# Score matmuls with paired heads and half-height low-order passes, plus reordered norm2 combinations and P4/P3 epilogue in the MLP

A Trainium2 kernel in Tile, reviewed for correctness before it was run.

## The reference

~~~python
import jax, jax.numpy as jnp
from jax import lax
import numpy as np
D_MODEL = 1024
BATCH = 1
SEQ = 1024
DEPTH = 1
A_HEADS = 4
A_DK = 128
A_DV = 128
A_CHUNK = 64
A_QK_W = A_HEADS * A_DK
A_V_W = A_HEADS * A_DV
B_HEADS = 8
B_KV_GROUPS = 2
B_HPG = B_HEADS // B_KV_GROUPS
B_HEAD_DIM = 64
B_Q_W = B_HEADS * B_HEAD_DIM
B_KV_W = B_KV_GROUPS * B_HEAD_DIM
CMP_LEN = 32
CMP_STRIDE = 16
CMP_HIDDEN = 256
SEL_LEN = 64
SEL_TOPK = 16
WINDOW = 512
Q_BLOCK = 128
FORCE_SCORE = 1e4
NEG = -1e30
ROPE_THETA = 500000.0
ROT_DIM = B_HEAD_DIM // 4
D_FF = 4 * D_MODEL
EPS = 1e-6
IN_SIZES = [A_QK_W, A_QK_W, A_V_W, A_V_W,
            B_Q_W, 6 * B_KV_W, 3 * B_HEADS,
            2 * D_MODEL]
N_IN = int(sum(IN_SIZES))
SPLIT_POINTS = [int(v) for v in np.cumsum(IN_SIZES)[:-1]]
kernel_name = "hgrn2_nsa_gated_hybrid"
def rmsnorm(x, g):
    xf = x.astype(jnp.float32)
    y = xf * lax.rsqrt(jnp.mean(xf * xf, axis=-1, keepdims=True) + EPS) * g.astype(jnp.float32)
    return y.astype(x.dtype)
def masked_softmax(s, mask):
    s = jnp.where(mask, s.astype(jnp.float32), NEG)
    m = jnp.max(s, axis=-1, keepdims=True)
    p = jnp.where(mask, jnp.exp(s - m), 0.0)
    return p / jnp.maximum(jnp.sum(p, axis=-1, keepdims=True), 1e-30)
def partial_rope(t, positions):
    half = ROT_DIM // 2
    inv_freq = ROPE_THETA ** (-jnp.arange(0, ROT_DIM, 2, dtype=jnp.float32) / ROT_DIM)
    ang = positions.astype(jnp.float32)[..., None] * inv_freq
    cos = jnp.cos(ang)[:, :, None, :].astype(t.dtype)
    sin = jnp.sin(ang)[:, :, None, :].astype(t.dtype)
    t1, t2, rest = t[..., :half], t[..., half:ROT_DIM], t[..., ROT_DIM:]
    return jnp.concatenate([t1 * cos - t2 * sin, t2 * cos + t1 * sin, rest], axis=-1)
def hgrn2_mixer(q, f_pre, v, g, lb, norm_g):
    bsz, s, _ = q.shape
    n = s // A_CHUNK
    f32 = jnp.float32
    f = lb + (1.0 - lb) * jax.nn.sigmoid(f_pre.astype(f32))
    k = 1.0 - f
    def heads(t, d):
        return t.astype(f32).reshape(bsz, n, A_CHUNK, A_HEADS, d).transpose(0, 3, 1, 2, 4)
    qh, kh, vh, lfh = heads(q, A_DK), heads(k, A_DK), heads(v, A_DV), heads(jnp.log(f), A_DK)
    b = jnp.cumsum(lfh, axis=3)
    b_last = b[..., -1:, :]
    q_dec = qh * jnp.exp(b)
    k_dec = kh * jnp.exp(-b)
    causal = jnp.tril(jnp.ones((A_CHUNK, A_CHUNK), dtype=bool))
    attn = jnp.where(causal, jnp.einsum('bhnsk,bhntk->bhnst', q_dec, k_dec), 0.0)
    o_intra = jnp.einsum('bhnst,bhntv->bhnsv', attn, vh)
    kv = jnp.einsum('bhntk,bhntv->nbhkv', kh * jnp.exp(b_last - b), vh)
    decay = jnp.exp(b_last[..., 0, :]).transpose(2, 0, 1, 3)
    def step(state, inp):
        dec, kv_n = inp
        return dec[..., None] * state + kv_n, state
    s0 = jnp.zeros((bsz, A_HEADS, A_DK, A_DV), f32)
    _, s_start = lax.scan(step, s0, (decay, kv))
    o_inter = jnp.einsum('bhnsk,nbhkv->bhnsv', q_dec, s_start)
    o = (o_intra + o_inter).transpose(0, 2, 3, 1, 4).reshape(bsz, s, A_HEADS, A_DV)
    o = rmsnorm(o, norm_g) * jax.nn.silu(g.astype(f32).reshape(bsz, s, A_HEADS, A_DV))
    return o.reshape(bsz, s, A_V_W).astype(q.dtype)
def nsa_mixer(q, kc_tok, vc_tok, ks, vs, kw, vw, gate_pre, positions,
              pe_k, pe_v, w1_k, w2_k, w1_v, w2_v):
    bsz, s, _ = q.shape
    G, HPG, HD = B_KV_GROUPS, B_HPG, B_HEAD_DIM
    def kvh(t):
        return t.reshape(bsz, s, G, HD)
    q = partial_rope(q.reshape(bsz, s, B_HEADS, HD), positions)
    kc_tok = partial_rope(kvh(kc_tok), positions)
    vc_tok = kvh(vc_tok)
    ks = partial_rope(kvh(ks), positions)
    kw = partial_rope(kvh(kw), positions)
    n_cmp = (s - CMP_LEN) // CMP_STRIDE + 1
    blk_idx = np.arange(n_cmp)[:, None] * CMP_STRIDE + np.arange(CMP_LEN)[None, :]
    def compress(tok, pe, w1, w2):
        blocks = tok[:, blk_idx] + pe[None, None, :, None, :]
        flat = blocks.transpose(0, 1, 3, 2, 4).reshape(bsz, n_cmp, G, CMP_LEN * HD)
        return (jax.nn.gelu(flat @ w1) @ w2).transpose(0, 2, 1, 3)
    kc = compress(kc_tok, pe_k, w1_k, w2_k)
    vc = compress(vc_tok, pe_v, w1_v, w2_v)
    cmp_end = jnp.asarray(blk_idx[:, -1], jnp.int32)
    n_slc = s // SEL_LEN
    cs = np.arange(n_cmp)[:, None] * CMP_STRIDE
    ss = np.arange(n_slc)[None, :] * SEL_LEN
    overlap = np.clip(np.minimum(cs + CMP_LEN, ss + SEL_LEN) - np.maximum(cs, ss), 0, None) / CMP_LEN
    overlap = jnp.asarray(overlap, jnp.float32)
    n_top = min(SEL_TOPK, n_slc)
    qg = q.reshape(bsz, s, G, HPG, HD).transpose(0, 2, 3, 1, 4) * (HD ** -0.5)
    ks_g = ks.transpose(0, 2, 1, 3)
    vs_g = kvh(vs).transpose(0, 2, 1, 3)
    pad = ((0, 0), (0, 0), (WINDOW, 0), (0, 0))
    kw_pad = jnp.pad(kw.transpose(0, 2, 1, 3), pad)
    vw_pad = jnp.pad(kvh(vw).transpose(0, 2, 1, 3), pad)
    gates = jax.nn.sigmoid(gate_pre.reshape(bsz, s, G, HPG, 3)).transpose(0, 2, 3, 1, 4)
    bi = jnp.arange(bsz)[:, None, None]
    gi = jnp.arange(G)[None, :, None]
    sel_off = jnp.arange(SEL_LEN)
    jblk = jnp.arange(n_slc)
    def block_fn(blk):
        q0 = blk * Q_BLOCK
        qb = lax.dynamic_slice_in_dim(qg, q0, Q_BLOCK, axis=3)
        gb = lax.dynamic_slice_in_dim(gates, q0, Q_BLOCK, axis=3)
        t = q0 + jnp.arange(Q_BLOCK)
        p_c = masked_softmax(jnp.einsum('bghqd,bgcd->bghqc', qb, kc),
                             cmp_end[None, :] <= t[:, None])
        o_c = jnp.einsum('bghqc,bgcd->bghqd', p_c.astype(vc.dtype), vc)
        imp = jnp.einsum('bghqc,cj->bgqj', p_c, overlap)
        cur = t // SEL_LEN
        causal_blk = jblk[None, :] <= cur[:, None]
        forced = (jblk[None, :] == 0) | (jblk[None, :] == cur[:, None]) | (jblk[None, :] == cur[:, None] - 1)
        imp = jnp.where(forced & causal_blk, FORCE_SCORE, imp)
        imp = jnp.where(causal_blk, imp, NEG)
        top_val, top_idx = lax.top_k(imp, n_top)
        tok_idx = top_idx[..., None] * SEL_LEN + sel_off
        tok_ok = (top_val > 0.5 * NEG)[..., None] & (tok_idx <= t[None, None, :, None, None])
        flat_idx = tok_idx.reshape(bsz, G, Q_BLOCK * n_top * SEL_LEN)
        k_sel = ks_g[bi, gi, flat_idx].reshape(bsz, G, Q_BLOCK, n_top * SEL_LEN, HD)
        v_sel = vs_g[bi, gi, flat_idx].reshape(bsz, G, Q_BLOCK, n_top * SEL_LEN, HD)
        p_s = masked_softmax(jnp.einsum('bghqd,bgqkd->bghqk', qb, k_sel),
                             tok_ok.reshape(bsz, G, 1, Q_BLOCK, n_top * SEL_LEN))
        o_s = jnp.einsum('bghqk,bgqkd->bghqd', p_s.astype(v_sel.dtype), v_sel)
        k_w = lax.dynamic_slice_in_dim(kw_pad, q0, WINDOW + Q_BLOCK, axis=2)
        v_w = lax.dynamic_slice_in_dim(vw_pad, q0, WINDOW + Q_BLOCK, axis=2)
        s_pos = q0 - WINDOW + jnp.arange(WINDOW + Q_BLOCK)
        m_w = (s_pos[None, :] <= t[:, None]) & (s_pos[None, :] > t[:, None] - WINDOW) & (s_pos[None, :] >= 0)
        p_w = masked_softmax(jnp.einsum('bghqd,bgkd->bghqk', qb, k_w), m_w)
        o_w = jnp.einsum('bghqk,bgkd->bghqd', p_w.astype(v_w.dtype), v_w)
        return gb[..., 0:1] * o_c + gb[..., 1:2] * o_s + gb[..., 2:3] * o_w
    out = lax.map(block_fn, jnp.arange(s // Q_BLOCK))
    return out.transpose(1, 0, 4, 2, 3, 5).reshape(bsz, s, B_Q_W)
def setup_inputs(seed: int = 0) -> dict:
    key = jax.random.key(seed)
    ks = jax.random.split(key, 20)
    f32 = jnp.float32
    def nrm(k, shape, scale):
        return jax.random.normal(k, shape, f32) * scale
    L = DEPTH
    x = jax.random.normal(ks[0], (BATCH, SEQ, D_MODEL), f32)
    offsets = jax.random.randint(ks[1], (BATCH, 1), 0, 2048, dtype=jnp.int32)
    positions = (offsets + jnp.arange(SEQ, dtype=jnp.int32)[None, :]).astype(jnp.int32)
    return {
        "x": x,
        "positions": positions,
        "norm1_g": 1.0 + nrm(ks[2], (L, D_MODEL), 0.02),
        "w_in": nrm(ks[3], (L, D_MODEL, N_IN), D_MODEL ** -0.5),
        "lb_param": nrm(ks[4], (L + 1, A_QK_W), 0.1),
        "hgrn_norm_g": 1.0 + nrm(ks[5], (L, A_DV), 0.02),
        "cmp_pe_k": nrm(ks[6], (L, CMP_LEN, B_HEAD_DIM), 0.1),
        "cmp_pe_v": nrm(ks[7], (L, CMP_LEN, B_HEAD_DIM), 0.1),
        "cmp_w1_k": nrm(ks[8], (L, CMP_LEN * B_HEAD_DIM, CMP_HIDDEN), (CMP_LEN * B_HEAD_DIM) ** -0.5),
        "cmp_w2_k": nrm(ks[9], (L, CMP_HIDDEN, B_HEAD_DIM), CMP_HIDDEN ** -0.5),
        "cmp_w1_v": nrm(ks[10], (L, CMP_LEN * B_HEAD_DIM, CMP_HIDDEN), (CMP_LEN * B_HEAD_DIM) ** -0.5),
        "cmp_w2_v": nrm(ks[11], (L, CMP_HIDDEN, B_HEAD_DIM), CMP_HIDDEN ** -0.5),
        "w_br_a": nrm(ks[12], (L, A_V_W, D_MODEL), A_V_W ** -0.5),
        "w_br_b": nrm(ks[13], (L, B_Q_W, D_MODEL), B_Q_W ** -0.5),
        "w_out": nrm(ks[14], (L, D_MODEL, D_MODEL), D_MODEL ** -0.5),
        "norm2_g": 1.0 + nrm(ks[15], (L, D_MODEL), 0.02),
        "w_ff1": nrm(ks[16], (L, D_MODEL, D_FF), D_MODEL ** -0.5),
        "w_ff2": nrm(ks[17], (L, D_FF, D_MODEL), D_FF ** -0.5),
        "final_g": 1.0 + nrm(ks[18], (D_MODEL,), 0.02),
    }
def reference(x, positions, norm1_g, w_in, lb_param, hgrn_norm_g, cmp_pe_k, cmp_pe_v,
              cmp_w1_k, cmp_w2_k, cmp_w1_v, cmp_w2_v, w_br_a, w_br_b, w_out,
              norm2_g, w_ff1, w_ff2, final_g):
    lb_all = jnp.cumsum(jax.nn.softmax(lb_param.astype(jnp.float32), axis=0), axis=0)
    h = x
    for l in range(DEPTH):
        xn = rmsnorm(h, norm1_g[l])
        proj = xn @ w_in[l]
        a_q, a_f, a_i, a_g, b_q, b_kv, b_gate, m_gate = jnp.split(proj, SPLIT_POINTS, axis=-1)
        kc, vc, ks_, vs_, kw_, vw_ = jnp.split(b_kv, 6, axis=-1)
        y_a = hgrn2_mixer(a_q, a_f, a_i, a_g, lb_all[l], hgrn_norm_g[l])
        y_b = nsa_mixer(b_q, kc, vc, ks_, vs_, kw_, vw_, b_gate, positions,
                        cmp_pe_k[l], cmp_pe_v[l], cmp_w1_k[l], cmp_w2_k[l], cmp_w1_v[l], cmp_w2_v[l])
        g_a, g_b = jnp.split(jax.nn.sigmoid(m_gate), 2, axis=-1)
        merged = g_a * (y_a @ w_br_a[l]) + g_b * (y_b @ w_br_b[l])
        h = h + merged @ w_out[l]
        hn = rmsnorm(h, norm2_g[l])
        h = h + jnp.square(jax.nn.relu(hn @ w_ff1[l])) @ w_ff2[l]
    return rmsnorm(h, final_g)
_drawn_inputs = setup_inputs
def setup_inputs(seed=0):
    import zlib
    import numpy as np
    out = dict(_drawn_inputs(seed))
    spreads = {}
    factors = {'norm1_g': 3.763,
     'hgrn_norm_g': 7.164,
     'cmp_pe_k': 8.0,
     'cmp_pe_v': 23.318,
     'norm2_g': 11.029,
     'final_g': 8.482}
    for name, (base, spread) in spreads.items():
        noise = np.random.default_rng([zlib.crc32(name.encode()), seed]).standard_normal(out[name].shape)
        drawn = base * np.exp(spread * noise) if base else spread * noise
        out[name] = __import__('jax').numpy.asarray(drawn.astype(out[name].dtype))
    for name, factor in factors.items():
        out[name] = (out[name] * factor).astype(out[name].dtype)
    return out
~~~

## The kernel before

This version passed the check below.

Parts that the change does not touch are left out, as marked.

~~~python
import math
from contextlib import ExitStack
import concourse.bass as bass
import concourse.tile as tile
from concourse import mybir
from concourse._compat import with_exitstack
from concourse.masks import make_identity
F32 = mybir.dt.float32
F32R = mybir.dt.float32r
BF = mybir.dt.bfloat16
I32 = mybir.dt.int32
AF = mybir.ActivationFunctionType
OP = mybir.AluOpType
AX = mybir.AxisListType
PSUM = bass.MemoryType.PSUM
T = 1024
D = 1024
NT = T // 128
KT = D // 128
FF = 4096
EPS = 1e-6
NEG = -1e30
NH = 8
NC_ = 63
NS4 = 32
CH = 2
LAG = 3
INV_FREQ = [1.0, 0.1939227432012558, 0.03760603070259094, 0.007292664609849453,
            0.0014142135623842478, 0.00027424818836152554, 5.3182957344688475e-05,
            1.0313385246263351e-05]
C_AQ, C_AF, C_AI, C_AG, C_BQ, C_KV, C_BG, C_MG = 0, 512, 1024, 1536, 2048, 2560, 3328, 3352
def split_const(v, bits=12):
# ... lines 33 to 41 left out
    return parts
def fb(ap):
    return ap.bitcast(F32)
@with_exitstack
def tile_hybrid_block(ctx, tc, x, positions, norm1_g, w_in, lb_param, hgrn_norm_g, pe_k, pe_v,
# ... lines 47 to 49 left out
    consts = ctx.enter_context(tc.tile_pool(name="consts", bufs=1))
    act = ctx.enter_context(tc.tile_pool(name="act", bufs=1))
    sl4 = ctx.enter_context(tc.tile_pool(name="sl4", bufs=1))
    small = ctx.enter_context(tc.tile_pool(name="small", bufs=1))
    ps = ctx.enter_context(tc.tile_pool(name="ps", bufs=1, space=PSUM))
    dram = ctx.enter_context(tc.tile_pool(name="dram", bufs=1, space=bass.MemoryType.DRAM))
    upper = ctx.enter_context(ExitStack())
    attc = upper.enter_context(tc.tile_pool(name="attc", bufs=1))
    x2 = x[0]
    w_in2 = w_in[0]
    def psA(name="psA"):
        return ps.tile([128, 1024], F32, name=name, tag="A", bufs=2)
    def psB(name="psB"):
        return ps.tile([128, 512], F32, name=name, tag="B", bufs=4)
    def s4(dt=F32, name="s4"):
        return sl4.tile([128, 1024], dt, name=name, tag="s4", bufs=NS4)
    def a8(name="a8"):
        return act.tile([128, 4, 512], F32R, name=name, tag="a8", bufs=8)
# ... lines 68 to 90 left out
    def load_x(t):
        xt = s4(name="xt")
        nc.sync.dma_start(xt, x2[t * 128:(t + 1) * 128, :])
        xtiles[t] = xt
    def load_row(src):
        g = s4(name="grow")
        nc.sync.dma_start(g, src.broadcast_to([128, D]))
# ... lines 98 to 135 left out
    W = Stream(4, 2)
# ... lines 137 to 158 left out
    ZSEQ = []
# ... lines 160 to 190 left out
    ident = consts.tile([128, 128], F32)
    make_identity(nc, ident)
    mhalf = consts.tile([128, 8], F32)
    nc.vector.memset(mhalf, -0.5)
    ones = consts.tile([1, 128], F32)
# ... lines 196 to 203 left out
    def rms_scale(src, scr, n):
        st = small.tile([128, 2], F32, name="st", tag="st", bufs=6)
# ... lines 206 to 208 left out
        return st[:, 1:2]
    def transposed(src, t, dst):
        sl = slice((t % 4) * 128, (t % 4 + 1) * 128)
        for q in range(2):
# ... lines 213 to 220 left out
    XT = [[(a8("xh"), a8("xl")) for _ in range(2)] for _ in range(2)]
# ... lines 222 to 228 left out
    def gemm_T(w, o=None):
# ... lines 230 to 236 left out
        return o
    def sigmoid(dst, src, tmp):
        nc.scalar.activation(tmp, src, AF.Exp, scale=-1.0)
        nc.scalar.activation(tmp, tmp, AF.Ln, bias=1.0)
        nc.scalar.activation(dst, tmp, AF.Exp, scale=-1.0)
    Q, SG, VG = {}, {}, {}
    yaT = {}
    XN = {}
    def norm1(t):
# ... lines 246 to 248 left out
        nc.vector.scalar_tensor_tensor(XN[t], xt, rs, pgb, op0=OP.mult, op1=OP.mult)
    def vg_pair(h, tp, wvg, prologue=False):
        pv = psB("pv")
        for e in range(2):
# ... lines 253 to 270 left out
        nc.vector.tensor_copy(vg[:, :, (tp % 2) * 2:(tp % 2) * 2 + 2, :].rearrange("p i e c -> p e i c"),
                              pv.rearrange("p (e i c) -> p e i c", e=2, i=2))
    def proj_vg(h, prologue=False):
        if prologue:
            norm1(0)
# ... lines 276 to 292 left out
    hng = attc.tile([128, 128], F32)
# ... lines 294 to 300 left out
    posi = attc.tile([8, 128], I32)
    nc.sync.dma_start(posi, positions[0].rearrange("(a p) -> a p", p=128))
    posf = attc.tile([8, 128], F32)
    nc.vector.tensor_copy(posf, posi)
    cols = attc.tile([128, 72], F32)
# ... lines 306 to 315 left out
    MAGIC = 1.5 * 2.0 ** 23
    trig = attc.tile([128, 2, 8, 8], F32)
# ... lines 318 to 346 left out
    lbc = attc.tile([128, 4], F32)
    nc.vector.tensor_tensor(lbc, lbe[:, 0], lbs, op=OP.mult)
    omc = attc.tile([128, 4], F32)
    nc.vector.tensor_scalar(omc, lbc, -1.0, 1.0, op0=OP.mult, op1=OP.add)
    nomc = attc.tile([128, 4], F32)
    nc.vector.tensor_scalar(nomc, omc, -1.0, None, op0=OP.mult)
    identb = attc.tile([128, 128], BF)
# ... lines 354 to 356 left out
    diag = attc.tile([128, 128], BF)
# ... lines 358 to 360 left out
    far = attc.tile([128, 128], BF)
# ... lines 362 to 364 left out
    cmask = attc.tile([128, 8, 64], BF)
    cvalid = attc.tile([128, 64], F32)
# ... lines 367 to 374 left out
    evod = attc.tile([128, 2, 128], F32R)
# ... lines 376 to 379 left out
    scan0 = attc.tile([128, 512], F32)
    nc.gpsimd.memset(scan0, 1.0)
    nc.gpsimd.memset(scan0.rearrange("p (a c) -> p a c", a=8)[:, :, 0:1], 0.0)
    def hgrn(h):
        S = None
        st = []
        for q4 in range(2):
# ... lines 387 to 395 left out
            cc = small.tile([128, 3, 4], F32, name="cc", tag="cc", bufs=2)
# ... lines 397 to 400 left out
            ec = small.tile([128, 3, 4], F32, name="ec", tag="ec", bufs=2)
# ... lines 402 to 432 left out
            for j in range(4):
# ... lines 434 to 437 left out
                if n < 7:
# ... lines 439 to 445 left out
                    S = S2
# ... lines 447 to 454 left out
            ss = small.tile([128, 2, 4], F32, name="ss", tag="ss", bufs=2)
# ... lines 456 to 484 left out
    ma_d = dram.tile([D, T], F32, name="ma_d")
    gb_d = dram.tile([D, T], F32, name="gb_d")
    GA = {}
# ... lines 488 to 508 left out
    gat = attc.tile([128, NT, 24], F32)
    kcS = attc.tile([128, 2, 64], F32)
    vcS = attc.tile([64, 2, 2, 64], F32R)
# ... lines 512 to 537 left out
    C = Stream(2, 1)
# ... lines 539 to 633 left out
    KV, QT = {}, {}
# ... lines 635 to 652 left out
    def rope2(v, th, i, n, tmp, eng=None):
# ... lines 654 to 664 left out
        eng.tensor_tensor(b, b, c, op=OP.mult)
        eng.tensor_tensor(a, a, tb, op=OP.subtract)
        eng.tensor_tensor(b, b, ta, op=OP.add)
    KXS = {}
    def prep_kv(th):
# ... lines 670 to 673 left out
        for i in range(2):
            kv6 = kvt[i].rearrange("p t (s g d) -> p t s g d", s=4, g=2)
            for br in range(2):
                rope2(kv6[:, :, 2 * br], th, i, 2, tmp[:, (i * 2 + br) * 64:(i * 2 + br) * 64 + 64],
                      nc.gpsimd if th else nc.vector)
                hi = vS[th, br][:, 2 * i:2 * i + 2, :, 0, :]
                nc.scalar.copy(hi, kv6[:, :, 2 * br + 1])
                nc.vector.tensor_tensor(vS[th, br][:, 2 * i:2 * i + 2, :, 1, :], kv6[:, :, 2 * br + 1], fb(hi),
                                        op=OP.subtract)
                yield 1300.0
        khr = s4(F32R, name="khr").rearrange("p (a i t d) -> p a i t d", a=4, i=2, t=2)
        for br in range(2):
            for g in range(2):
                kx = KXS[th, br, g] = s4(name="kx").rearrange("p (t x e d) -> p t x e d", t=4, x=2, e=2)
                for i in range(2):
                    src = kvt[i].rearrange("p t (s g d) -> p t s g d", s=4, g=2)[:, :, 2 * br, g]
                    kd_ = kx[:, 2 * i:2 * i + 2]
                    kh_ = khr[:, br * 2 + g, i]
                    nc.scalar.copy(kh_, src)
                    nc.gpsimd.tensor_tensor(kd_[:, :, 1, 0, :], src, fb(kh_), op=OP.subtract)
                    for x_, s_ in ((0, fb(kh_)), (1, kd_[:, :, 1, 0, :])):
                        for e in range(1 if x_ else 0, 2):
                            nc.gpsimd.tensor_scalar(kd_[:, :, x_, e, :], s_, 1.0, 0.0, op0=OP.mult, op1=OP.add)
                yield 1300.0
        del KV[th]
    def prep(th):
        qt = QT[th]
        qS[th] = [a8("qS") for _ in range(2)]
        kS[th] = [a8("kS") for _ in range(2)]
        tmp = s4(name="rtmp")
        for i in range(2):
            rope2(qt[i].rearrange("p t (h d) -> p t h d", h=NH), th, i, NH, tmp[:, i * 256:256 + i * 256])
            yield 1300.0 * th
        QX = {}
        def split_q(h2):
            qx = QX[h2] = s4(F32R, name="qx").rearrange("p (h t x d) -> p h t x d", h=2, t=4, x=2)
            for i in range(2):
                src = qt[i].rearrange("p t (h d) -> p h t d", h=NH)[:, h2:h2 + 2]
                hi = qx[:, :, 2 * i:2 * i + 2, 0, :]
                nc.scalar.copy(hi, src)
                nc.vector.tensor_tensor(qx[:, :, 2 * i:2 * i + 2, 1, :], src, fb(hi), op=OP.subtract)
        for br in range(2):
            for g in range(2):
                kx = KXS.pop((th, br, g))
                for x_ in range(2):
                    pt = psB("ptk")
                    for j in range(4):
                        nc.tensor.transpose(pt[:, j * 128:(j + 1) * 128],
                                            kx[:, j, x_].rearrange("p e d -> p (e d)"), ident)
                    dst = kS[th][br][:, g * 2 + x_, :]
                    if x_:
                        nc.scalar.copy(dst, pt)
                    else:
                        nc.vector.tensor_copy(dst, pt)
                if br:
                    split_q(g * 2)
                yield 800.0
        for h2 in range(0, NH, 2):
            qx = QX.pop(h2)
            for e in range(2):
                h = h2 + e
                pt = psB("ptq")
                for j in range(4):
                    nc.tensor.transpose(pt[:, j * 128:(j + 1) * 128],
                                        fb(qx[:, e, j]).rearrange("p x d -> p (x d)"), ident)
                dst = qS[th][h // 4][:, h % 4, :]
                if h % 2:
                    nc.scalar.mul(dst, pt, 0.125)
                else:
                    nc.vector.tensor_scalar(dst, pt, 0.125, None, op0=OP.mult)
            if h2 + 4 < NH:
                split_q(h2 + 4)
            yield 800.0
        del QT[th]
# ... lines 748 to 752 left out
    PC = {}
    PP = {}
    def scores(qb, g):
        th, qj = qb // 4, qb % 4
        qsl = slice(qj * 128, (qj + 1) * 128)
        k_lo = max(0, qb - 4)
        if g == 0:
            pcm = psA("pcm")[:, :512]
            for h in range(NH):
                nc.tensor.matmul(pcm[:, h * 64:(h + 1) * 64], fb(qS[th][h // 4][:, h % 4, qsl]), kcS[:, h // 4, :],
                                 start=h == 0, stop=False)
            nc.tensor.matmul(pcm, identb, cmask[:, qb, None, :].to_broadcast([128, NH, 64]), start=False, stop=True)
            cst = small.tile([128, 3, 8], F32, name="cst", tag="cst", bufs=2)
            pcm3 = pcm.rearrange("p (h c) -> p h c", h=NH)
            nc.vector.tensor_reduce(cst[:, 0], pcm3, axis=AX.X, op=OP.max, negate=True)
            Pc = pcp.tile([128, 512], F32, name="Pc", tag="h2", bufs=2).rearrange("p (h c) -> p h c", h=NH)
            nc.vector.tensor_tensor(Pc, pcm3, cst[:, 0, :, None].to_broadcast([128, NH, 64]), op=OP.add)
            nc.scalar.activation(Pc, Pc, AF.Exp)
            if qb == 0:
                nc.vector.tensor_tensor(Pc, Pc, cvalid[:, None, :].to_broadcast([128, NH, 64]), op=OP.mult)
            nc.vector.tensor_reduce(cst[:, 1], Pc, axis=AX.X, op=OP.add)
            nc.vector.tensor_scalar(cst[:, 1], cst[:, 1], 1e-30, None, op0=OP.max)
            nc.vector.reciprocal(cst[:, 1], cst[:, 1])
            nc.vector.tensor_tensor(cst[:, 2], cst[:, 1], gat[:, qb, 0:24:3], op=OP.mult)
            nc.gpsimd.tensor_tensor(Pc, Pc, cst[:, 2, :, None].to_broadcast([128, NH, 64]), op=OP.mult)
            PC[qb] = Pc
            yield
        den = small.tile([128, 3, 8], F32, name="den", tag="den", bufs=3)
        pair = 2 if qb < 4 else 1
        for br, kb0 in ((0, 0), (1, k_lo)):
            nk = (qb + 1 - kb0) * 128
            for h0 in range(0, 4, pair):
                sc = psA("sc")
                for hh in range(h0, h0 + pair):
                    off = (hh - h0) * 512
                    for half in range(2):
                        a, e = max(kb0, half * 4), min(qb + 1, half * 4 + 4)
                        if a >= e:
                            continue
                        cs = slice(off + a * 128, off + e * 128)
                        ks = slice((a % 4) * 128, (a % 4 + e - a) * 128)
                        masks = [(k, m) for k, m in ((qb, diag), (qb - 4, far))
                                 if a <= k < e and (m is diag or br == 1)]
                        for x_ in range(2):
                            nc.tensor.matmul(sc[:, cs], qS[th][g][:, hh, qsl], kS[half][br][:, g * 2 + x_, ks],
                                             start=x_ == 0, stop=x_ == 1 and not masks)
                        for mi, (k, m) in enumerate(masks):
                            nc.tensor.matmul(sc[:, off + k * 128:off + (k + 1) * 128], identb, m, start=False,
                                             stop=mi == len(masks) - 1)
                i0 = br * 4 + h0
                sv = sc.rearrange("p (h k) -> p h k", h=pair)[:, :, kb0 * 128:(qb + 1) * 128]
                nc.vector.tensor_reduce(den[:, 2, i0:i0 + pair], sv, axis=AX.X, op=OP.max, negate=True)
                for hh in range(h0, h0 + pair):
                    i = br * 4 + hh
                    if qb < 4:
                        if br == 0:
                            PP[qb, g, 8 + hh] = s4(name="P")
                        PP[qb, g, i] = PP[qb, g, 8 + hh][:, br * 512:br * 512 + nk]
                    else:
                        PP[qb, g, i] = s4(name="P")[:, :nk]
                    nc.scalar.activation(PP[qb, g, i], sv[:, hh - h0], AF.Exp, bias=den[:, 2, i:i + 1],
                                         accum_out=den[:, 0, i:i + 1])
                if h0 + pair == 4:
                    bs = slice(br * 4, br * 4 + 4)
                    nc.vector.tensor_scalar(den[:, 1, bs], den[:, 0, bs], 1e-30, None, op0=OP.max)
                    nc.vector.reciprocal(den[:, 1, bs], den[:, 1, bs])
                    for h_ in range(4):
                        i = br * 4 + h_
                        pv_ = PP[qb, g, i]
                        nc.gpsimd.tensor_scalar(pv_, pv_, den[:, 1, i:i + 1],
                                                gat[:, qb, (g * 4 + h_) * 3 + 1 + br:(g * 4 + h_) * 3 + 2 + br],
                                                op0=OP.mult, op1=OP.mult)
                yield
    def t_step(qb, g, br, k):
        n = 63 if br == 2 else 128
        pt = psB("pT")
        k_lo = max(0, qb - 4)
        for hh in range(4):
            if br == 2:
                src = PC[qb][:, g * 4 + hh, :63]
            else:
                k_ = k if br == 0 else k - k_lo
                src = PP[qb, g, br * 4 + hh][:, k_ * 128:(k_ + 1) * 128]
            nc.tensor.transpose(pt[:n, hh * 128:(hh + 1) * 128], src, ident)
        pth = s4(F32R, name="pth").rearrange("p (x c) -> p x c", x=2)
        nc.scalar.copy(pth[:n, 0], pt[:n])
        nc.vector.tensor_tensor(pth[:n, 1], pt[:n], fb(pth[:n, 0]), op=OP.subtract)
        return pth
    def finish(qb, g, oT):
        th, qj = qb // 4, qb % 4
        qsl = slice(qj * 128, (qj + 1) * 128)
        oh = s4(F32R, name="oh").rearrange("p (x a c) -> p x a c", x=2, a=4)
        o3 = oT.rearrange("p (a c) -> p a c", a=4)
        nc.scalar.copy(oh[:, 0], o3)
        nc.vector.tensor_tensor(oh[:, 1], o3, fb(oh[:, 0]), op=OP.subtract)
        yield
        yield
        if (th, 0) not in yb:
            for g_ in range(2):
                yb[th, g_] = (s4(F32R, name="ybh").rearrange("p (a c) -> p a c", a=2),
# ... lines 853 to 855 left out
        for e in range(2):
            for x_ in range(2):
                nc.tensor.matmul(py3, evod[:, e], oh[:, x_, e:4:2, :], start=e == 0 and x_ == 0,
                                 stop=e == 1 and x_ == 1)
        hi, lo = yb[th, g]
        nc.scalar.copy(hi[:, :, qsl], py3)
        nc.vector.tensor_tensor(lo[:, :, qsl], py3, fb(hi[:, :, qsl]), op=OP.subtract)
    pcp = upper.enter_context(tc.tile_pool(name="pcp", bufs=1))
# ... lines 864 to 869 left out
    def merge(th, lag):
        ts_ = slice(th * 512, (th + 1) * 512)
        M[th] = [(a8("mh"), a8("ml")) for _ in range(2)]
        gms = []
        for ct in range(KT):
            if ct % 2 == 0:
                wb = W.get()
            cs = slice((ct % 2) * 128, (ct % 2) * 128 + 128)
            while len(gms) < min(KT, ct + 2):
                gm = s4(name="gm").rearrange("p (x c) -> p x c", x=2)
                cn = len(gms)
                nc.sync.dma_start(gm[:, 0], ma_d[cn * 128:(cn + 1) * 128, ts_])
                nc.sync.dma_start(gm[:, 1], gb_d[cn * 128:(cn + 1) * 128, ts_])
                gms.append(gm)
            gm = gms[ct]
            gms[ct] = None
            pz = psB("pz")
            for kt in range(4):
                hi, lo = yb[th, kt // 2]
                mm3(pz, (wb[0][:, kt, cs], wb[1][:, kt, cs]), (hi[:, kt % 2, :], lo[:, kt % 2, :]), kt == 0, kt == 3)
                if kt == 1:
                    yield lag
            nc.vector.tensor_tensor(gm[:, 1], gm[:, 1], pz, op=OP.mult)
            mh, ml = M[th][ct // 4][0][:, ct % 4, :], M[th][ct // 4][1][:, ct % 4, :]
            nc.vector.tensor_tensor(gm[:, 0], gm[:, 0], gm[:, 1], op=OP.add)
            nc.scalar.copy(mh, gm[:, 0])
            nc.vector.tensor_tensor(ml, gm[:, 0], fb(mh), op=OP.subtract)
            yield lag
    def attend():
        for _ in scores(0, 0):
            yield 1300.0
        nxt, n_done, n_all = scores(0, 1), 0, 4
        fin, pths, oTs = [], {}, {}
        for si in range(len(steps) + LAG):
            if si < len(steps):
                qb, g, br, k, i, n = steps[si]
                u = units.index((qb, g))
                if i == 0 and si:
                    for _ in nxt:
                        yield 1300.0
                    if u + 1 < len(units):
                        if units[u + 1] == (4, 0):
                            drain(pr)
                        if units[u + 1] == (7, 1):
                            W.stop = 10 ** 9
                            W.ensure(n_before_merge + 1, 0)
                        nb, ng = units[u + 1]
                        nxt, n_done, n_all = scores(nb, ng), 0, (4 if nb < 4 else 8) + (ng == 0)
                    else:
                        nxt = iter(())
                        W.stop, W.load, W.ahead = 10 ** 9, 1, 1
                        zb[0] = spawn(merge(0, 2600.0), 5200.0)
                pths[si] = t_step(qb, g, br, k)
                want = -(-(i + 1) * n_all // n)
                while n_done < want:
                    if next(nxt, 0) == 0:
                        break
                    n_done += 1
            j = si - LAG
            if j >= 0:
# ... lines 930 to 939 left out
                m = 63 if br == 2 else 128
                for x_ in range(2):
                    nc.tensor.matmul(oT, vv, pth[:m, x_], start=i == 0 and x_ == 0, stop=i == n - 1 and x_ == 1)
                for f in list(fin):
                    if next(f, 0) == 0:
                        fin.remove(f)
                if i == n - 1:
                    f = finish(qb, g, oTs.pop((qb, g)))
                    next(f)
                    fin.append(f)
            yield 1300.0
# ... lines 951 to 964 left out
    PP = PC = None
    W.load, W.ahead = 4, 3
    upper.close()
    mlp = ctx.enter_context(tc.tile_pool(name="mlp", bufs=1, reuse_waits="tile"))
    h_d = dram.tile([T, D], F32, name="h_d")
    XO, HN, HS1 = {}, {}, []
    class Two:
        def __init__(self, name):
# ... lines 973 to 975 left out
    class One:
        def __init__(self, name):
            self.t = a8(name)
        def kt(self, k):
            return self.t[:, k, :]
    def turned(nm, srcs, i):
        if nm not in XO:
            kind = Two if nm in ("S2", "S3", "S4") else One
            XO[nm] = (kind("xoh"), kind("xol"))
        pt = psB("pt")
        two = isinstance(XO[nm][0], Two)
        n = 0
        for k in range(2 * (i // 2), 2 * (i // 2) + 2) if two else range(4):
            for j in range(2 * (i % 2), 2 * (i % 2) + 2) if two else (i,):
                nc.tensor.transpose(pt[:, n * 128:(n + 1) * 128], srcs[j][:, k * 128:(k + 1) * 128], ident)
                n += 1
        p3 = pt.rearrange("p (a c) -> p a c", a=2 if two else 4)
        h, l = [x_.t[i // 2][:, :, (i % 2) * 256:(i % 2) * 256 + 256] if two else x_.t[:, :, i * 128:(i + 1) * 128]
                for x_ in XO[nm]]
        nc.scalar.copy(h, p3)
        nc.vector.tensor_tensor(l, p3, fb(h), op=OP.subtract)
    def norm2(th, hs_):
        for j in range(4):
            t = th * 4 + j
            nc.sync.dma_start(h_d[t * 128:(t + 1) * 128, :], hs_[j])
            hn = HN[t] = s4(name="hn")
            rs = rms_scale(hs_[j], hn, D)
            nc.vector.scalar_tensor_tensor(hn, hs_[j], rs, g2b, op0=OP.mult, op1=OP.mult)
            yield 2600.0
            if th == 0:
                for q, nm in enumerate(("A11", "A12")):
                    turned(nm, [HN[x_][:, q * 512:(q + 1) * 512] if x_ == j else None for x_ in range(4)], j)
                yield 1000.0
                continue
            if j % 2 == 0:
                HS1.append(s4(name="hs1"))
            a11, a12, a21, a22 = HN[j][:, :512], HN[j][:, 512:], hn[:, :512], hn[:, 512:]
            s1 = HS1[j // 2][:, (j % 2) * 512:(j % 2) * 512 + 512]
            nc.vector.tensor_tensor(s1, a21, a22, op=OP.add)
            nc.gpsimd.tensor_tensor(a21, a11, a21, op=OP.subtract)
            nc.vector.tensor_tensor(a11, s1, a11, op=OP.subtract)
            nc.gpsimd.tensor_tensor(a12, a12, a11, op=OP.subtract)
            yield 1000.0
    def turn(nm, banks):
        x0, c0 = {"S1": (None, 0), "S2": (0, 0), "S3": (4, 0), "S4": (0, 512), "A22": (4, 512)}[nm]
        srcs = [HS1[j // 2][:, (j % 2) * 512:(j % 2) * 512 + 512] if x0 is None else HN[x0 + j][:, c0:c0 + 512]
                for j in range(4)]
        for i in banks:
            turned(nm, srcs, i)
    NP = FF // 256
    FORDER = ("P1", "P6", "P7", "P2", "P5", "P4", "P3")
    FX = {"P1": "A11", "P2": "A12", "P3": "S4", "P4": "A22", "P5": "S1", "P6": "S2", "P7": "S3"}
    FW = {"P1": "B11", "P2": "B21", "P3": "B22", "P4": "T4", "P5": "T1", "P6": "T2", "P7": "T3"}
    W1R, W1S, FOP, PB = {}, {}, {}, {}
    u_d = [dram.tile([7, 128, 512], F32, name="u_d") for _ in range(NP)]
    RING = {}
    def ring(key, n, i, dt=F32):
        r = RING.setdefault(key, {})
        if i % n not in r:
            r[i % n] = s4(dt, name=key)
        return r[i % n]
    def f1_load(p):
        W1R[p] = []
        for q in range(2):
            r = ring("w1r", 4, 2 * p + q).rearrange("p (a c) -> p a c", a=4)
            nc.sync.dma_start(r, w_cols(w_ff1[0], p * 256, 256, k0=4 * q, k=4))
            W1R[p].append(r)
        W1S[p] = {"B11": W1R[p][0][:, :, :128], "B21": W1R[p][1][:, :, :128], "B22": W1R[p][1][:, :, 128:]}
    def f1_sums(p):
        b11, b21, b22 = [W1S[p][x_] for x_ in ("B11", "B21", "B22")]
        b12 = W1R[p][0][:, :, 128:]
        ta, tb = [ring("w1t", 4, 2 * p + q).rearrange("p (x a c) -> p x a c", x=2, a=4) for q in range(2)]
        sub = lambda o, x_, y_: nc.gpsimd.tensor_tensor(o, x_, y_, op=OP.subtract)
        sub(ta[:, 0], b12, b11)
        sub(ta[:, 1], b22, ta[:, 0])
        sub(tb[:, 0], b22, b12)
        sub(tb[:, 1], b21, ta[:, 1])
        W1S[p].update(T1=ta[:, 0], T2=ta[:, 1], T3=tb[:, 0], T4=tb[:, 1])
    def split2(src, op, shape):
        h, l = [op[:, x_ * 512:(x_ + 1) * 512].rearrange("p (a c) -> p a c", a=shape) for x_ in range(2)]
        nc.scalar.copy(h, src)
        nc.vector.tensor_tensor(l, src, fb(h), op=OP.subtract)
        return h, l
    n_op = [0]
    def f1_prep(p, nm):
        if nm == FORDER[4 if p < 2 else 3] and p < NP - 1:
            f1_sums(p + 1)
        FOP[p, nm] = split2(W1S[p][FW[nm]], ring("w1op", 5, n_op[0], F32R), 4)
# ... lines 1064 to 1068 left out
    UP = {}
    def f1_prod(p, nm):
        if nm == "P1":
            PB[p] = {"a": psB("f1a")}
        elif nm == "P6":
            pa = psA("f1c")
            PB[p].update(c=pa[:, :512], e=pa[:, 512:])
        elif nm == "P7":
# ... lines 1077 to 1081 left out
        for kt in range(4):
            for i, (w_, x_) in enumerate(((h, xh), (h, xl), (l, xh))):
                nc.tensor.matmul(dst, w_[:, kt, :], x_.kt(kt), start=first and kt == 0 and i == 0,
                                 stop=kt == 3 and i == 2, skip_group_check=True)
        post = UP.setdefault(p, {})
        ps_ = PB[p]
        add = lambda o, a, b: nc.vector.tensor_tensor(o, a, b, op=OP.add)
# ... lines 1089 to 1091 left out
        if nm == "P1":
            post["p1"] = mlp.tile([128, 512], F32, name="p1", tag="p1", bufs=2)
            nc.scalar.copy(post["p1"], ps_["a"])
        elif nm == "P6":
            post["u2"] = mlp.tile([128, 512], F32, name="u2", tag="u2", bufs=2)
            add(post["u2"], ps_["c"], post["p1"])
        elif nm == "P7":
            post["u3"] = mlp.tile([128, 512], F32, name="u3", tag="u3", bufs=2)
            add(post["u3"], ps_["d"], post["u2"])
        elif nm == "P2":
            ua = post["ua"] = ring("ua", 2, p).rearrange("p (x c) -> p x c", x=2)
            nc.scalar.activation(ua[:, 0], ps_["a"], AF.Relu)
            nc.gpsimd.tensor_tensor(ua[:, 0], ua[:, 0], ua[:, 0], op=OP.mult)
        elif nm == "P5":
            ua = post["ua"]
            ud = post["ud"] = ring("ud", 1, 0)[:, (p % 2) * 512:(p % 2) * 512 + 512]
            add(ud, ps_["e"], post["u3"])
            sq(ud, nc.vector)
            nc.sync.dma_start(u_d[p][6], ud)
            nc.gpsimd.tensor_tensor(ua[:, 1], ua[:, 0], ud, op=OP.add)
            nc.sync.dma_start(u_d[p][0:2].rearrange("x p c -> p x c"), ua)
        elif nm == "P4":
            ud = post["ud"]
            ub = post["ub"] = ring("ub", 2, p).rearrange("p (x c) -> p x c", x=2)
            add(ub[:, 0], ps_["d"], post["u2"])
            sq(ub[:, 0], nc.vector)
            nc.gpsimd.tensor_tensor(ub[:, 1], ub[:, 0], ud, op=OP.add)
            nc.vector.tensor_tensor(ub[:, 0], ub[:, 0], post["ua"][:, 0], op=OP.subtract)
            nc.sync.dma_start(u_d[p][2:4].rearrange("x p c -> p x c"), ub)
        else:
            uc = ring("uc", 2, p).rearrange("p (x c) -> p x c", x=2)
            add(uc[:, 0], ps_["e"], post["u2"])
            sq(uc[:, 0], nc.gpsimd)
            add(uc[:, 1], post["ua"][:, 0], uc[:, 0])
            nc.vector.tensor_tensor(uc[:, 0], uc[:, 0], post["ud"], op=OP.subtract)
            nc.sync.dma_start(u_d[p][4:6].rearrange("x p c -> p x c"), uc)
            del UP[p], PB[p]
    GORDER = (
        (3, ((0, 0), None, 0), ((1, 0, 1), (1, 1, -1))),
        (5, ((1, 1), None, 0), ((0, 1, 1), (0, 0, -1))),
        (1, ((0, 0), (1, 1), 1), ((0, 0, 1), (1, 1, 1))),
        (6, ((1, 0), (0, 0), -1), ((0, 0, 1), (1, 0, 1))),
        (0, ((0, 1), (1, 1), -1), ((0, 1, 1), (1, 1, 1))),
        (4, ((1, 0), (1, 1), 1), ((0, 0, 1),)),
        (2, ((0, 0), (0, 1), 1), ((1, 1, 1),)),
    )
    LAST = 6
    ACC = {}
    GR, GOP, GB, GW = {}, {}, {}, {}
    fg = []
    def g_load(i, p):
        slot, (b1, b2, sg), _ = GORDER[i]
        t0 = s4(name="gr").rearrange("p (x c) -> p x c", x=2)
        nc.sync.dma_start(t0[:, 0], u_d[p][slot])
        def blk(b):
            r0 = (2 * p + b[0]) * 128
            return w_ff2[0][r0:r0 + 128, b[1] * 512:(b[1] + 1) * 512]
        if b2 is None:
            nc.sync.dma_start(t0[:, 1], blk(b1))
            GR[i, p] = (t0, None)
        else:
            n = (i * NP + p) % 8
            if n // 2 not in GW:
                GW[n // 2] = act.tile([128, 4, 512], F32, name="gw", tag="a8", bufs=8)
            t1 = GW[n // 2][:, 2 * (n % 2):2 * (n % 2) + 2]
            nc.sync.dma_start(t1[:, 0], blk(b1))
            nc.sync.dma_start(t1[:, 1], blk(b2))
            GR[i, p] = (t0, t1)
    def g_prep(i, p):
        t0, t1 = GR.pop((i, p))
        if t1 is not None:
            nc.gpsimd.tensor_tensor(t0[:, 1], t1[:, 0], t1[:, 1], op=OP.add if GORDER[i][1][2] > 0 else OP.subtract)
        GOP[i, p] = (split2(t0[:, 0:1], s4(F32R, name="gu"), 1), split2(t0[:, 1:2], s4(F32R, name="gx"), 1))
    def g_mm(i, p, js):
        (uh, ul), (wh, wl) = GOP[i, p]
        for j in js:
            sl = slice(j * 128, (j + 1) * 128)
            mm3(GB[i][j], (uh[:, 0, sl], ul[:, 0, sl]), (wh[:, 0], wl[:, 0]), p == 0, p == NP - 1)
    def g_post(i, j):
        for th, dh, sg in GORDER[i][2]:
            a = ACC[th * 4 + j][:, dh * 512:(dh + 1) * 512]
            nc.vector.tensor_tensor(a, a, GB[i][j], op=OP.add if sg > 0 else OP.subtract)
    def g_banks(i):
        pa = psA("gA")
        GB[i] = [pa[:, :512], pa[:, 512:], psB("gB"), psB("gB")]
    FS = {}
    def finish_h(t):
        o = s4(name="o")
        st = small.tile([128, 3], F32, name="stf", tag="stf", bufs=4)
# ... lines 1181 to 1204 left out
    AHEAD, LOADS = 4, 7
    n_prep, n_load = [0], [n_f]
    def ahead(s):
        while n_load[0] < min(len(seq), s + LOADS + 1):
            g_load(*seq[n_load[0]][1:])
            n_load[0] += 1
        while n_prep[0] < min(len(seq), s + AHEAD + 1):
            k, a, b = seq[n_prep[0]]
            (f1_prep if k == "f" else g_prep)(a, b)
            n_prep[0] += 1
    g2b = load_row(norm2_g)
    for th in range(2):
        if th == 0:
            drain(zb.pop(0))
        else:
            for _ in merge(1, 0.0):
                pump(1300)
        hs_ = []
        for j in range(4):
            t = th * 4 + j
            hx = s4(name="hx")
            nc.sync.dma_start(hx, x2[t * 128:(t + 1) * 128, :])
            hs_.append(hx)
        for dh in range(2):
            ws = [W.get() for _ in range(4)]
            if th == 1 and dh == 0:
                drain(n2)
                f1_load(0)
                f1_sums(0)
            if th == 1 and dh == 1:
                n21 = norm2(1, hs_)
                f1_load(1)
            for j in range(4):
                p = psB("po")
                sl = slice(j * 128, (j + 1) * 128)
                for kt in range(KT):
                    w = ws[kt // 2]
                    mh, ml = M[th][kt // 4][0][:, kt % 4, sl], M[th][kt // 4][1][:, kt % 4, sl]
                    mm3(p, (mh, ml), (w[0][:, kt % 2, :], w[1][:, kt % 2, :]), kt == 0, kt == KT - 1)
                    if kt == 3:
                        pump(2600)
                hv = hs_[j][:, dh * 512:(dh + 1) * 512]
                nc.vector.tensor_tensor(hv, hv, p, op=OP.add)
                if th == 1 and dh == 1:
                    next(n21)
                    if j == 2:
                        ahead(-1)
                    next(n21)
                pump(2600)
            del ws
        del M[th]
        if th == 0:
            n2 = spawn(norm2(0, hs_))
        else:
            ahead(0)
            hs_ = None
    yb = None
    TURNS = {0: (("S2", (0, 2)),), 1: (("S3", (0, 2)),), 2: (("S2", (1, 3)), ("S3", (1, 3))),
             3: (("S1", range(4)),), 4: (("A22", range(4)),), 5: (("S4", range(4)),)}
    for s, (k, a, b) in enumerate(seq):
        ahead(s)
        if k == "f":
            f1_prod(a, b)
            for nm, banks in TURNS.get(s, ()):
                turn(nm, banks)
            continue
        i, p = a, b
        if p == 0:
# ... lines 1273 to 1276 left out
        if p == NP // 2 and i == 0:
                fg.append(load_row(final_g.rearrange("(o d) -> o d", o=1)))
                for t in range(NT):
                    if t % 2 == 0:
                        at8 = act.tile([128, 4, 512], F32, name="acc", tag="a8", bufs=8)
                    ACC[t] = at8[:, 2 * (t % 2):2 * (t % 2) + 2].rearrange("p a c -> p (a c)")
                    nc.sync.dma_start(ACC[t], h_d[t * 128:(t + 1) * 128, :])
        last = i == 6
        if not last or p < NP - LAST:
            g_mm(i, p, range(4))
            del GOP[i, p]
        elif p == NP - 1:
# ... lines 1289 to 1293 left out
            GOP.clear()
        if i and p < 4:
            g_post(i - 1, p)
            if last:
                finish_t(p)
        if last and 4 <= p < 8:
            finish_h(p)
_INS = ['x', 'positions', 'norm1_g', 'w_in', 'lb_param', 'hgrn_norm_g', 'cmp_pe_k', 'cmp_pe_v', 'cmp_w1_k',
        'cmp_w2_k', 'cmp_w1_v', 'cmp_w2_v', 'w_br_a', 'w_br_b', 'w_out', 'norm2_g', 'w_ff1', 'w_ff2', 'final_g']
def kernel(**inputs):
# ... lines 1304 to 1308 left out
    for name in _INS:
        a = np.ascontiguousarray(inputs[name])
        arrays[f"in_{name}_dram"] = a
        args.append(nc.dram_tensor(f"in_{name}_dram", a.shape, mybir.dt.from_np(a.dtype), kind="ExternalInput").ap())
    args.append(nc.dram_tensor("out_0_dram", (1, T, D), F32, kind="ExternalOutput").ap())
# ... lines 1314 to 1318 left out
~~~

## The change

The low-order key pass of the attention scores only needs the high part of q. Odd heads therefore store q as (lo, hi) instead of (hi, lo), so two heads' low-order matmuls use opposite halves of the PE rows and can overlap. Scores are now produced two heads at a time for every query block, and the yield count is adjusted to match. In the MLP, the Strassen-style input sums run one tile behind the norm, and the P4 subtraction and store move behind P3 to shorten dependent chains.

~~~diff
--- before.py
+++ after.py
@@ -707,12 +707,13 @@
         QX = {}
         def split_q(h2):
             qx = QX[h2] = s4(F32R, name="qx").rearrange("p (h t x d) -> p h t x d", h=2, t=4, x=2)
             for i in range(2):
-                src = qt[i].rearrange("p t (h d) -> p h t d", h=NH)[:, h2:h2 + 2]
-                hi = qx[:, :, 2 * i:2 * i + 2, 0, :]
-                nc.scalar.copy(hi, src)
-                nc.vector.tensor_tensor(qx[:, :, 2 * i:2 * i + 2, 1, :], src, fb(hi), op=OP.subtract)
+                for e in range(2):
+                    src = qt[i].rearrange("p t (h d) -> p h t d", h=NH)[:, h2 + e]
+                    hi = qx[:, e, 2 * i:2 * i + 2, e, :]
+                    nc.scalar.copy(hi, src)
+                    nc.vector.tensor_tensor(qx[:, e, 2 * i:2 * i + 2, 1 - e, :], src, fb(hi), op=OP.subtract)
         for br in range(2):
             for g in range(2):
                 kx = KXS.pop((th, br, g))
                 for x_ in range(2):
@@ -777,43 +778,53 @@
             nc.gpsimd.tensor_tensor(Pc, Pc, cst[:, 2, :, None].to_broadcast([128, NH, 64]), op=OP.mult)
             PC[qb] = Pc
             yield
         den = small.tile([128, 3, 8], F32, name="den", tag="den", bufs=3)
-        pair = 2 if qb < 4 else 1
         for br, kb0 in ((0, 0), (1, k_lo)):
             nk = (qb + 1 - kb0) * 128
-            for h0 in range(0, 4, pair):
-                sc = psA("sc")
-                for hh in range(h0, h0 + pair):
-                    off = (hh - h0) * 512
+            for h0 in (0, 2):
+                if qb < 4:
+                    sc = psA("sc")
+                    scs = [sc[:, :512], sc[:, 512:]]
+                else:
+                    scs = [psA("sc") for _ in range(2)]
+                for x_ in range(2):
                     for half in range(2):
                         a, e = max(kb0, half * 4), min(qb + 1, half * 4 + 4)
                         if a >= e:
                             continue
-                        cs = slice(off + a * 128, off + e * 128)
-                        ks = slice((a % 4) * 128, (a % 4 + e - a) * 128)
                         masks = [(k, m) for k, m in ((qb, diag), (qb - 4, far))
                                  if a <= k < e and (m is diag or br == 1)]
-                        for x_ in range(2):
-                            nc.tensor.matmul(sc[:, cs], qS[th][g][:, hh, qsl], kS[half][br][:, g * 2 + x_, ks],
-                                             start=x_ == 0, stop=x_ == 1 and not masks)
-                        for mi, (k, m) in enumerate(masks):
-                            nc.tensor.matmul(sc[:, off + k * 128:off + (k + 1) * 128], identb, m, start=False,
-                                             stop=mi == len(masks) - 1)
+                        ks = slice((a % 4) * 128, (a % 4 + e - a) * 128)
+                        for d_ in range(2):
+                            rows = slice(d_ * 64, d_ * 64 + 64) if x_ else slice(0, 128)
+                            nc.tensor.matmul(scs[d_][:, a * 128:e * 128], qS[th][g][rows, h0 + d_, qsl],
+                                             kS[half][br][rows, g * 2 + x_, ks], start=x_ == 0,
+                                             stop=x_ == 1 and not masks)
+                        for d_ in range(2 if x_ else 0):
+                            for mi, (k, m) in enumerate(masks):
+                                nc.tensor.matmul(scs[d_][:, k * 128:(k + 1) * 128], identb, m, start=False,
+                                                 stop=mi == len(masks) - 1)
                 i0 = br * 4 + h0
-                sv = sc.rearrange("p (h k) -> p h k", h=pair)[:, :, kb0 * 128:(qb + 1) * 128]
-                nc.vector.tensor_reduce(den[:, 2, i0:i0 + pair], sv, axis=AX.X, op=OP.max, negate=True)
-                for hh in range(h0, h0 + pair):
+                ksl = slice(kb0 * 128, (qb + 1) * 128)
+                if qb < 4:
+                    sv = sc.rearrange("p (h k) -> p h k", h=2)[:, :, ksl]
+                    nc.vector.tensor_reduce(den[:, 2, i0:i0 + 2], sv, axis=AX.X, op=OP.max, negate=True)
+                else:
+                    for d_ in range(2):
+                        nc.vector.tensor_reduce(den[:, 2, i0 + d_:i0 + d_ + 1], scs[d_][:, ksl], axis=AX.X,
+                                                op=OP.max, negate=True)
+                for hh in range(h0, h0 + 2):
                     i = br * 4 + hh
                     if qb < 4:
                         if br == 0:
                             PP[qb, g, 8 + hh] = s4(name="P")
                         PP[qb, g, i] = PP[qb, g, 8 + hh][:, br * 512:br * 512 + nk]
                     else:
                         PP[qb, g, i] = s4(name="P")[:, :nk]
-                    nc.scalar.activation(PP[qb, g, i], sv[:, hh - h0], AF.Exp, bias=den[:, 2, i:i + 1],
+                    nc.scalar.activation(PP[qb, g, i], scs[hh - h0][:, ksl], AF.Exp, bias=den[:, 2, i:i + 1],
                                          accum_out=den[:, 0, i:i + 1])
-                if h0 + pair == 4:
+                if h0 == 2:
                     bs = slice(br * 4, br * 4 + 4)
                     nc.vector.tensor_scalar(den[:, 1, bs], den[:, 0, bs], 1e-30, None, op0=OP.max)
                     nc.vector.reciprocal(den[:, 1, bs], den[:, 1, bs])
                     for h_ in range(4):
@@ -913,9 +924,9 @@
                         if units[u + 1] == (7, 1):
                             W.stop = 10 ** 9
                             W.ensure(n_before_merge + 1, 0)
                         nb, ng = units[u + 1]
-                        nxt, n_done, n_all = scores(nb, ng), 0, (4 if nb < 4 else 8) + (ng == 0)
+                        nxt, n_done, n_all = scores(nb, ng), 0, 4 + (ng == 0)
                     else:
                         nxt = iter(())
                         W.stop, W.load, W.ahead = 10 ** 9, 1, 1
                         zb[0] = spawn(merge(0, 2600.0), 5200.0)
@@ -994,29 +1005,37 @@
                 for x_ in XO[nm]]
         nc.scalar.copy(h, p3)
         nc.vector.tensor_tensor(l, p3, fb(h), op=OP.subtract)
     def norm2(th, hs_):
-        for j in range(4):
-            t = th * 4 + j
-            nc.sync.dma_start(h_d[t * 128:(t + 1) * 128, :], hs_[j])
-            hn = HN[t] = s4(name="hn")
-            rs = rms_scale(hs_[j], hn, D)
-            nc.vector.scalar_tensor_tensor(hn, hs_[j], rs, g2b, op0=OP.mult, op1=OP.mult)
-            yield 2600.0
+        for j in range(5):
+            if j < 4:
+                t = th * 4 + j
+                nc.sync.dma_start(h_d[t * 128:(t + 1) * 128, :], hs_[j])
+                hn = HN[t] = s4(name="hn")
+                rs = rms_scale(hs_[j], hn, D)
+                nc.vector.scalar_tensor_tensor(hn, hs_[j], rs, g2b, op0=OP.mult, op1=OP.mult)
+                yield 2600.0
             if th == 0:
-                for q, nm in enumerate(("A11", "A12")):
-                    turned(nm, [HN[x_][:, q * 512:(q + 1) * 512] if x_ == j else None for x_ in range(4)], j)
-                yield 1000.0
+                if j < 4:
+                    for q, nm in enumerate(("A11", "A12")):
+                        turned(nm, [HN[x_][:, q * 512:(q + 1) * 512] if x_ == j else None for x_ in range(4)], j)
+                    yield 1000.0
                 continue
-            if j % 2 == 0:
+            if j == 0:
+                continue
+            i = j - 1
+            if i % 2 == 0:
                 HS1.append(s4(name="hs1"))
-            a11, a12, a21, a22 = HN[j][:, :512], HN[j][:, 512:], hn[:, :512], hn[:, 512:]
-            s1 = HS1[j // 2][:, (j % 2) * 512:(j % 2) * 512 + 512]
+            hm = HN[4 + i]
+            a11, a12, a21, a22 = HN[i][:, :512], HN[i][:, 512:], hm[:, :512], hm[:, 512:]
+            s1 = HS1[i // 2][:, (i % 2) * 512:(i % 2) * 512 + 512]
             nc.vector.tensor_tensor(s1, a21, a22, op=OP.add)
             nc.gpsimd.tensor_tensor(a21, a11, a21, op=OP.subtract)
             nc.vector.tensor_tensor(a11, s1, a11, op=OP.subtract)
             nc.gpsimd.tensor_tensor(a12, a12, a11, op=OP.subtract)
-            yield 1000.0
+    def drain_gen(g):
+        for _ in g:
+            pass
     def turn(nm, banks):
         x0, c0 = {"S1": (None, 0), "S2": (0, 0), "S3": (4, 0), "S4": (0, 512), "A22": (4, 512)}[nm]
         srcs = [HS1[j // 2][:, (j % 2) * 512:(j % 2) * 512 + 512] if x0 is None else HN[x0 + j][:, c0:c0 + 512]
                 for j in range(4)]
@@ -1115,17 +1134,18 @@
             ub = post["ub"] = ring("ub", 2, p).rearrange("p (x c) -> p x c", x=2)
             add(ub[:, 0], ps_["d"], post["u2"])
             sq(ub[:, 0], nc.vector)
             nc.gpsimd.tensor_tensor(ub[:, 1], ub[:, 0], ud, op=OP.add)
-            nc.vector.tensor_tensor(ub[:, 0], ub[:, 0], post["ua"][:, 0], op=OP.subtract)
-            nc.sync.dma_start(u_d[p][2:4].rearrange("x p c -> p x c"), ub)
         else:
+            ub = post["ub"]
             uc = ring("uc", 2, p).rearrange("p (x c) -> p x c", x=2)
             add(uc[:, 0], ps_["e"], post["u2"])
             sq(uc[:, 0], nc.gpsimd)
             add(uc[:, 1], post["ua"][:, 0], uc[:, 0])
             nc.vector.tensor_tensor(uc[:, 0], uc[:, 0], post["ud"], op=OP.subtract)
             nc.sync.dma_start(u_d[p][4:6].rearrange("x p c -> p x c"), uc)
+            nc.vector.tensor_tensor(ub[:, 0], ub[:, 0], post["ua"][:, 0], op=OP.subtract)
+            nc.sync.dma_start(u_d[p][2:4].rearrange("x p c -> p x c"), ub)
             del UP[p], PB[p]
     GORDER = (
         (3, ((0, 0), None, 0), ((1, 0, 1), (1, 1, -1))),
         (5, ((1, 1), None, 0), ((0, 1, 1), (0, 0, -1))),
@@ -1248,15 +1268,15 @@
                 if th == 1 and dh == 1:
                     next(n21)
                     if j == 2:
                         ahead(-1)
-                    next(n21)
                 pump(2600)
             del ws
         del M[th]
         if th == 0:
             n2 = spawn(norm2(0, hs_))
         else:
+            drain_gen(n21)
             ahead(0)
             hs_ = None
     yb = None
     TURNS = {0: (("S2", (0, 2)),), 1: (("S3", (0, 2)),), 2: (("S2", (1, 3)), ("S3", (1, 3))),
~~~

## The check

The check is the build for the chip, then a run in the instruction-level simulator with its race detector on. The run must end, and the outputs must be finite and agree with the reference within bounds. The ways it can end:

A. it passes
B. a data race: two accesses to the same memory (SBUF, PSUM or DRAM) that nothing orders, a PSUM bank conflict among them
C. a semaphore race: a wait that different increments can meet, or an increment or clear that is not ordered with a wait and can change what the wait sees
D. deadlock or hang: instructions wait on each other for ever, whether the build finds the cycle, the simulator stops, or the run times out
E. NaN or inf turns up in an output or on the way
F. wrong values: finite, but they differ from the reference by more than the check allows
G. a read of memory that was never written or still holds another tile's data, or an access out of bounds
H. the build refuses the kernel: no space, an operand or instruction that the hardware rules do not allow, or a check of the builder such as low-precision accumulation
I. the chip stops the program with an error

## The review, before the run

**Layout of q.** `split_q` writes hi to `qx[:, e, 2 * i:2 * i + 2, e, :]` and lo to slot `1 - e`. Over e, i and x, every element of `qx` is written before the transposes. After the transpose, even heads hold hi in rows 0–63 and odd heads hold hi in rows 64–127.
- The x_=0 pass uses all 128 rows against (k_hi; k_hi), so swapping the halves leaves the sum alone.
- The x_=1 pass uses `slice(d_ * 64, d_ * 64 + 64)`. With h0 in (0, 2), d_ is the parity of the head, so it picks q_hi.
- Its key rows 64–127 are written, because the e=1 copy of k_lo is made by `range(1 if x_ else 0, 2)`.
- The compressed scores multiply all rows by `kcS`. That fill is not shown, but it must already repeat kc in both halves for hi + lo to work.

**Numerics.** Only q_lo·k_lo is lost, about 2^-24 relative with 12-bit splits. All 16 blocks are selected (`n_top` equals `n_slc`), so no top-k choice can flip.

**PSUM groups and banks.** For qb < 4, `scs` is the two banks of one tile and only half 0 runs. For qb ≥ 4 there are two tiles of two banks, one bank per (d_, half).
- Each bank sees one `start` (x_=0), then x_=1, then its masks, with `stop` on the last one.
- Interleaved groups are always in different banks, so no start clears another group's bits.
- Within a pair, the two row tiles (d_=0 at row 0, d_=1 at row 64) never write the same bank, so the row-tile collision in the Trainium skill's PSUM page cannot occur between them.
- The masks are full-height and follow in order. For br 1 and qb 4–7, `far` falls in half 0 and `diag` in half 1.

**Operands.** lhsT and rhs share start partition 0 or 64 with K=64, which are legal row positions in the skill's tensor-engine page. Float32r at row 64 is the one new operand form.

**PSUM slots.** Tag A has two slots, and qb ≥ 4 now takes both at once. `pcm` is first written earlier and freed by its reduce and add. Each pair is freed by its reduces and exps. `oT` spans 512 columns, which fits tag B; its allocation is hidden. If it sat in A, the pair would deadlock against the unit in progress. The prep and merge work that runs beside attention uses `psB`.

**s4 slots (32).** A yield now creates two P tiles instead of one. Against `n_all` of 8 or 9 before and 4 or 5 now, at most one extra P is live mid-unit. The end-of-unit total of 8 is unchanged. The up to four `pth` tiles in flight can be consumed without a new s4 slot, so one extra P does not close a cycle.

**Yield counts.** `scores` yields 4 times, plus 1 when g is 0, for every qb. This matches `4 + (ng == 0)`. No use of `pair`, `off` or `cs` remains.

**norm2.** For th=1 the four `next(n21)` calls stop at norm 0, norm 1, sums 0 + norm 2, and sums 1 + norm 3. `drain_gen` then runs sums 2 and 3.
- None of the four calls can raise StopIteration.
- Each norm j follows the dh=1 add into `hs_[j]`.
- `hm = HN[4 + i]` is the right tile.
- A11 and A12 were turned before `drain(n2)` returned, so the in-place updates are safe.
- All sums precede the first `turn`, and the j=2 `ahead(-1)` only prepares weights.

**P4/P3.** `ub[:, 1]` still reads `ub[:, 0]` before the delayed subtract, and Tile orders that pair. `ua` and `ub` have two ring slots, so neither is reused before p+2. At the last f step, `g_load` reaches only about p=6 of the first product, well behind the stores.

**Least trusted place:** the pair `scs = [psA("sc") for _ in range(2)]` together with the half-height float32r matmuls.

A 86%, B 2%, C 0.5%, D 4.5%, E 0.5%, F 2.5%, G 1%, H 2.5%, I 0.5%.

Forecast: A.

## The result

The version passed the check. It also gave the right result on a Trainium2 chip.

## Which parts matter

Each of these was run through the same check:

- the change without its part at lines 1119 to 1128 (from `nc.vector.tensor_tensor(ub[:, 0], ub[:, 0], post["ua"][:, 0], op=OP.su`) of the kernel before: passed the check

## Why

**Swapped q halves.** `hi = qx[:, e, 2 * i:2 * i + 2, e, :]` puts the high part in slot e, and the subtract fills slot `1 - e`. After the transpose, an even head has q_hi in rows 0–63 and an odd head has it in rows 64–127.

The high-order key pass contracts all 128 rows against k_hi stored twice, so the order of the halves does not matter. The low-order pass takes `slice(d_ * 64, d_ * 64 + 64)`. Since h0 is 0 or 2, d_ is the head's parity and the slice is q_hi. With the old layout kept, odd heads would have computed q_lo·k_lo and lost q_hi·k_lo (not run).

The dropped q_lo·k_lo term is the product of two split remainders. `n_top` is min(16, 1024/64) = 16, so no block choice depends on it.

The compressed scores read all rows of the same `qS` against `kcS`. The swap is safe there only if both halves of `kcS` hold the same keys. The fill of `kcS` is among the lines left out; the right result is consistent with it.

**PSUM groups.** For qb < 4 only half 0 runs, and `scs = [sc[:, :512], sc[:, 512:]]` gives each head one bank. For qb ≥ 4 each head has its own two-bank tile, one bank per half.

In every bank the order is one `start=x_ == 0`, then the x_=1 matmul, then its masks. When masks exist, `stop` moves to the last one. Two row tiles that may overlap always have different d_, hence different banks. Sending both heads to one bank would have broken the row-tile rule the review cites, and the second start would have cleared the first group's bits (not run).

**PSUM slots.** Tag A has `bufs=2`, and for qb ≥ 4 one pair takes both slots. `pcm` is written earlier and freed by its reduce and its add. Each pair is freed by its reduces and exps, which come before the next pair in code order. A third tag-A tile held across a pair would have been the danger; the allocation of `oT` is left out above.

**Yield counts and P tiles.** `scores` yields twice per branch, so 4, plus 1 when g is 0. `4 + (ng == 0)` agrees. For a next unit with qb ≥ 4 and g=1, at fraction f of the current unit, the P tiles made go from ceil(8f) to 2·ceil(4f), at most one more. The bound of one more also holds for g=0, and the total stays 8.

**norm2.** For th=1 the generator has four yields, and the loop calls `next(n21)` four times. Those calls run norm 0, norm 1, sums 0 with norm 2, and sums 1 with norm 3. `drain_gen(n21)` runs sums 2 and 3.

Keeping the second `next(n21)` would have raised StopIteration on the fifth call. Without the drain, `HS1[1]` would not exist when S1 is turned (neither run). `drain(n2)` comes before, so A11 and A12 were already taken from `HN[0..3]`.

**P4/P3.** `FORDER` ends P4, P3, so `post["ub"]` exists and `del UP[p]` follows its last use. `ub[:, 1]` reads `ub[:, 0]` before the delayed in-place subtract. The run without this part also passed, so the check is met with either order.

**Not settled.** No run isolates the attention or norm2 parts. Nothing above shows whether the half-height matmuls really overlap or whether the kernel got faster.

## On a chip

The chip run gave the right result, so values are confirmed there as well as in the simulator. The Trainium skill's PSUM page says that two row tiles of one tiling mode writing one bank and quadrant raise an error or, on very narrow outputs, give silently wrong sums, and nothing above shows whether the simulator models this. The code keeps the two heads in different banks, and the right result on the chip is consistent with that.

## The review in hindsight

The forecast of A was right. Two steps decided it: working out that d_ equals the head's parity, so the row slice always meets q_hi, and listing the writes of each bank, so that interleaved groups and row tiles never share one. The counts of yields against `next(n21)` and of `n_all` closed the host-side risks.

One argument is thinner than it reads. "The up to four `pth` tiles in flight can be consumed without a new s4 slot" covers the matmuls into `oT`, but `finish` takes an s4 tile for `oh` before it frees an `oT`. The full chain was not followed, and the tag of `oT` is in lines left out above. The "about 2^-24" figure also rests on an assumed 12-bit split. Neither changed the result, and the review named the hidden `oT` and `kcS` as conditions.

## What to carry to other kernels

When operand halves are swapped for some heads, list every reader of the buffer: readers that contract all rows need the other operand to be the same in both halves, and readers that slice rows must slice by the same parity. When a generator is restructured, count its yields against every `next` and every progress total, and check that whatever follows the last yield is still run.
